# Start-up of the first FFN: sum of squares, splitting of early weight tiles and placement of the norm matmuls moved between ScalarE, VectorE, GpSimd and TensorE

A Trainium2 kernel in raw Bass, reviewed for correctness before it was run.

## The reference

~~~python
import math
import jax, jax.numpy as jnp
from jax import lax
import numpy as np
D_MODEL = 1024
BATCH = 1
SEQ = 512
DEPTH = 2
CHUNK = 64
N_HEADS_DN = 8
HEAD_DIM_DN = 128
KEY_WIDTH = N_HEADS_DN * HEAD_DIM_DN
SHORT_CONV = 4
CONV_CH = D_MODEL
DW_WIDTH = 31
D_FF = 2816
IN_COLS = 4 * KEY_WIDTH + 2 * N_HEADS_DN + 2 * CONV_CH + 2 * D_MODEL
EPS = 1e-6
kernel_name = 'hybrid_gdn_conformer_macaron_trunk'
def rmsnorm(x, w):
    xf = x.astype(jnp.float32)
    y = xf * lax.rsqrt(jnp.mean(xf * xf, axis=-1, keepdims=True) + EPS)
    return (y * w.astype(jnp.float32)).astype(x.dtype)
def l2norm(x):
    xf = x.astype(jnp.float32)
    return xf * lax.rsqrt(jnp.sum(xf * xf, axis=-1, keepdims=True) + EPS)
def swiglu(x, w_gate, w_up, w_down):
    return (jax.nn.silu(x @ w_gate) * (x @ w_up)) @ w_down
def causal_depthwise_conv(x, w):
    width = w.shape[0]
    return lax.conv_general_dilated(
        x, w[:, None, :].astype(x.dtype), window_strides=(1,),
        padding=[(width - 1, 0)], dimension_numbers=('NWC', 'WIO', 'NWC'),
        feature_group_count=x.shape[-1])
def gated_delta_chunked(q, k, v, g, beta):
    bsz, seq, heads, dk = q.shape
    dv = v.shape[-1]
    n_chunks = seq // CHUNK
    def to_chunks(t):
        return t.reshape(bsz, n_chunks, CHUNK, heads, -1).transpose(0, 3, 1, 2, 4)
    q, k, v = to_chunks(q), to_chunks(k), to_chunks(v)
    g = g.reshape(bsz, n_chunks, CHUNK, heads).transpose(0, 3, 1, 2)
    beta = beta.reshape(bsz, n_chunks, CHUNK, heads).transpose(0, 3, 1, 2)
    gc = jnp.cumsum(g, axis=-1)
    idx = jnp.arange(CHUNK)
    strict = idx[:, None] > idx[None, :]
    incl = idx[:, None] >= idx[None, :]
    diff = gc[..., :, None] - gc[..., None, :]
    decay_strict = jnp.exp(jnp.where(strict, diff, -jnp.inf))
    decay_incl = jnp.exp(jnp.where(incl, diff, -jnp.inf))
    kb = k * beta[..., None]
    m = jnp.einsum('bhnid,bhnjd->bhnij', kb, k) * decay_strict
    eye = jnp.eye(CHUNK, dtype=m.dtype)
    rhs = jnp.concatenate([v * beta[..., None], kb * jnp.exp(gc)[..., None]], axis=-1)
    sol = lax.linalg.triangular_solve(eye + m, rhs, left_side=True, lower=True)
    u, w = sol[..., :dv], sol[..., dv:]
    attn = jnp.einsum('bhnid,bhnjd->bhnij', q, k) * decay_incl
    g_last = gc[..., -1]
    qd = q * jnp.exp(gc)[..., None]
    kd = k * jnp.exp(g_last[..., None] - gc)[..., None]
    xs = tuple(jnp.moveaxis(t, 2, 0) for t in (u, w, qd, kd, attn, jnp.exp(g_last)))
    def step(state, inp):
        u_c, w_c, qd_c, kd_c, a_c, eg = inp
        v_new = u_c - jnp.einsum('bhck,bhkv->bhcv', w_c, state)
        o = jnp.einsum('bhck,bhkv->bhcv', qd_c, state) + jnp.einsum('bhij,bhjv->bhiv', a_c, v_new)
        state = state * eg[..., None, None] + jnp.einsum('bhck,bhcv->bhkv', kd_c, v_new)
        return state, o
    s0 = jnp.zeros((bsz, heads, dk, dv), jnp.float32)
    _, o = lax.scan(step, s0, xs)
    return o.transpose(1, 0, 3, 2, 4).reshape(bsz, seq, heads, dv)
def hybrid_mixer(h, w_in, qkv_conv_w, a_log, dt_bias, head_norm, w_a_out,
                 dw_conv_w, dw_conv_b, conv_norm, w_b_out, w_o):
    bsz, seq, _ = h.shape
    proj = h @ w_in
    bounds = np.cumsum([3 * KEY_WIDTH, KEY_WIDTH, N_HEADS_DN, N_HEADS_DN, 2 * CONV_CH]).tolist()
    qkv, g_out, a, b, glu, gates = jnp.split(proj, bounds, axis=-1)
    qkv = jax.nn.silu(causal_depthwise_conv(qkv, qkv_conv_w))
    q, k, v = jnp.split(qkv, 3, axis=-1)
    shp = (bsz, seq, N_HEADS_DN, HEAD_DIM_DN)
    q = l2norm(q.reshape(shp)) * (HEAD_DIM_DN ** -0.5)
    k = l2norm(k.reshape(shp))
    v = v.reshape(shp).astype(jnp.float32)
    beta = jax.nn.sigmoid(b.astype(jnp.float32))
    g = -jnp.exp(a_log.astype(jnp.float32)) * jax.nn.softplus(
        a.astype(jnp.float32) + dt_bias.astype(jnp.float32))
    o = gated_delta_chunked(q, k, v, g, beta)
    o = rmsnorm(o, head_norm) * jax.nn.silu(g_out.reshape(shp).astype(jnp.float32))
    y_a = o.reshape(bsz, seq, KEY_WIDTH).astype(h.dtype) @ w_a_out
    val, gt = jnp.split(glu, 2, axis=-1)
    c = val * jax.nn.sigmoid(gt)
    c = causal_depthwise_conv(c, dw_conv_w) + dw_conv_b
    c = jax.nn.silu(rmsnorm(c, conv_norm))
    y_b = c @ w_b_out
    gate_a, gate_b = jnp.split(gates, 2, axis=-1)
    merged = jax.nn.sigmoid(gate_a) * y_a + jax.nn.sigmoid(gate_b) * y_b
    return merged @ w_o
def setup_inputs(seed: int = 0) -> dict:
    key = jax.random.key(seed)
    ks = jax.random.split(key, 24)
    def nrm(k, shape, scale):
        return jax.random.normal(k, shape, jnp.float32) * scale
    def gain(k, shape):
        return 1.0 + 0.02 * jax.random.normal(k, shape, jnp.float32)
    dt = jnp.exp(jax.random.uniform(ks[9], (DEPTH, N_HEADS_DN), jnp.float32,
                                    minval=float(np.log(1e-3)), maxval=float(np.log(1e-1))))
    return {
        'x': nrm(ks[0], (BATCH, SEQ, D_MODEL), 1.0),
        'ffn1_norm': gain(ks[1], (DEPTH, D_MODEL)),
        'ffn1_w_gate': nrm(ks[2], (DEPTH, D_MODEL, D_FF), D_MODEL ** -0.5),
        'ffn1_w_up': nrm(ks[3], (DEPTH, D_MODEL, D_FF), D_MODEL ** -0.5),
        'ffn1_w_down': nrm(ks[4], (DEPTH, D_FF, D_MODEL), D_FF ** -0.5),
        'mix_norm': gain(ks[5], (DEPTH, D_MODEL)),
        'w_in': nrm(ks[6], (DEPTH, D_MODEL, IN_COLS), D_MODEL ** -0.5),
        'qkv_conv_w': nrm(ks[7], (DEPTH, SHORT_CONV, 3 * KEY_WIDTH), SHORT_CONV ** -0.5),
        'a_log': jnp.log(jax.random.uniform(ks[8], (DEPTH, N_HEADS_DN), jnp.float32,
                                            minval=1.0, maxval=16.0)),
        'dt_bias': dt + jnp.log(-jnp.expm1(-dt)),
        'head_norm': gain(ks[10], (DEPTH, HEAD_DIM_DN)),
        'w_a_out': nrm(ks[11], (DEPTH, KEY_WIDTH, D_MODEL), KEY_WIDTH ** -0.5),
        'dw_conv_w': nrm(ks[12], (DEPTH, DW_WIDTH, CONV_CH), DW_WIDTH ** -0.5),
        'dw_conv_b': nrm(ks[13], (DEPTH, CONV_CH), 0.02),
        'conv_norm': gain(ks[14], (DEPTH, CONV_CH)),
        'w_b_out': nrm(ks[15], (DEPTH, CONV_CH, D_MODEL), CONV_CH ** -0.5),
        'w_o': nrm(ks[16], (DEPTH, D_MODEL, D_MODEL), D_MODEL ** -0.5),
        'ffn2_norm': gain(ks[17], (DEPTH, D_MODEL)),
        'ffn2_w_gate': nrm(ks[18], (DEPTH, D_MODEL, D_FF), D_MODEL ** -0.5),
        'ffn2_w_up': nrm(ks[19], (DEPTH, D_MODEL, D_FF), D_MODEL ** -0.5),
        'ffn2_w_down': nrm(ks[20], (DEPTH, D_FF, D_MODEL), D_FF ** -0.5),
        'final_norm': gain(ks[21], (D_MODEL,)),
    }
def reference(x, ffn1_norm, ffn1_w_gate, ffn1_w_up, ffn1_w_down, mix_norm, w_in,
              qkv_conv_w, a_log, dt_bias, head_norm, w_a_out, dw_conv_w, dw_conv_b,
              conv_norm, w_b_out, w_o, ffn2_norm, ffn2_w_gate, ffn2_w_up, ffn2_w_down,
              final_norm):
    for l in range(DEPTH):
        x = x + 0.5 * swiglu(rmsnorm(x, ffn1_norm[l]), ffn1_w_gate[l], ffn1_w_up[l], ffn1_w_down[l])
        x = x + hybrid_mixer(rmsnorm(x, mix_norm[l]), w_in[l], qkv_conv_w[l], a_log[l], dt_bias[l],
                             head_norm[l], w_a_out[l], dw_conv_w[l], dw_conv_b[l], conv_norm[l],
                             w_b_out[l], w_o[l])
        x = x + 0.5 * swiglu(rmsnorm(x, ffn2_norm[l]), ffn2_w_gate[l], ffn2_w_up[l], ffn2_w_down[l])
    return rmsnorm(x, final_norm)
_drawn_inputs = setup_inputs
def setup_inputs(seed=0):
    import zlib
    import numpy as np
    out = dict(_drawn_inputs(seed))
    spreads = {}
    factors = {'ffn1_norm': 4.189,
     'mix_norm': 3.152,
     'head_norm': 24.451,
     'dw_conv_b': 11.435,
     'conv_norm': 36.358,
     'ffn2_norm': 15.62,
     'final_norm': 20.375}
    for name, (base, spread) in spreads.items():
        noise = np.random.default_rng([zlib.crc32(name.encode()), seed]).standard_normal(out[name].shape)
        drawn = base * np.exp(spread * noise) if base else spread * noise
        out[name] = __import__('jax').numpy.asarray(drawn.astype(out[name].dtype))
    for name, factor in factors.items():
        out[name] = (out[name] * factor).astype(out[name].dtype)
    return out
~~~

## The kernel before

This version passed the check below.

Parts that the change does not touch are left out, as marked.

~~~python
from contextlib import ExitStack
import numpy as np
import concourse.bass as bass
from concourse import mybir
from concourse.alu_op_type import AluOpType as ALU
P = 128
DEPTH, SEQ, D, FF, HEADS = 2, 512, 1024, 2816, 8
KT = D // P
FT = FF // P
NC = SEQ // P
TAPS, SC = 31, 4
CONV = TAPS + 1
EPS = 1e-6
SLOTS = 4
UNIT = KT * P
DSPLIT = [(0, 8), (8, 16), (16, 22)]
F32, F32R = mybir.dt.float32, mybir.dt.float32r
ACT = mybir.ActivationFunctionType
R_F1, R_D1, R_H, R_T, R_O, R_F2, R_D2, R_LAYER = 0, 11, 17, 29, 37, 39, 50, 56
V_F1, V_D1, V_H, V_T, V_O, V_F2, V_D2, V_LAYER = 0, 11, 17, 18, 24, 26, 37, 43
G_LAYER = 13
PRE = 3
C_Q, C_K, C_V, C_G, C_AB, C_VAL, C_GT, C_GA, C_GB = 0, D, 2 * D, 3 * D, 4 * D, 4 * D + 16, 5 * D + 16, 6 * D + 16, 7 * D + 16
PR_DW, PR_B, PR_CN, PR_F1, PR_MIX, PR_F2, PR_QKV, PR_N = 0, 31, 32, 33, 34, 35, 36, 48
I_ID, I_INCL, I_M1T, I_CAP, I_LV = 0, 1, 2, 3, 4
LEVELS = 6
N_CONST = I_LV + LEVELS
AB_V, AB_G = 15, 13
HS_G, HS_GC, HS_NEG, HS_BETA, HS_KD, HS_GL, HS_N = 0, 1, 2, 3, 4, 5, 6
# ... lines 30 to 46 left out
PE_ORDER = "H H gr kt H kk kq H so H H H x2t vt H H H xt0 y0 H H fb xy0".split()
# ... lines 48 to 52 left out
HALVES = 12
LATE = 6
assert PE_ORDER.count("H") == 6 * HALVES, PE_ORDER.count("H")
PE_STEPS = [x for x in PE_ORDER if x not in ("H", "so", "fb")]
PE_TAIL = ["so", "fb"]
DVE_STEPS = ["hs", "kT", "qT", "dmin", "skE", "rden", "bnk2", "neg", "NT", "x2T", "vT", "yd0", "attnT"]
# ... lines 59 to 62 left out
DVE_TAIL = ["og", "vE", "oF", "ohi", "olo"]
ACT_STEPS = ["thk", "thq", "XTI", "thv", "ksq", "eg", "decT", "kd", "n0", "n1"]
ACT_AFTER = [["n4", "sgc"], ["n2"], ["n3"], ["n5"], ["vs"], []]
# ... lines 66 to 68 left out
POOL_STEPS = ["qd", "rk"]
ACT_DENSE = ["q_raw", "q_tap", "k_raw", "k_tap", "v_raw", "v_tap", "g_th", "val", "gt_th"]
DVE_DENSE = ["dcol", "q1", "q2", "q3", "k1", "k2", "k3", "v1", "v2", "v3"]
def trunk(nc, x, ffn1_norm, ffn1_w_gate, ffn1_w_up, ffn1_w_down, mix_norm, w_in, qkv_conv_w, a_log,
# ... lines 73 to 75 left out
    with ExitStack() as ctx:
# ... lines 77 to 103 left out
        YD = sb("YD", [2 * P])
# ... lines 105 to 134 left out
        S, R, VN = (sb(n, [P]) for n in ("S", "R", "VN"))
# ... lines 136 to 167 left out
        bank = [ctx.enter_context(nc.psum_tensor(f"bank{i}", [P, SEQ], F32)) for i in range(8)]
        def sem(name):
            return ctx.enter_context(nc.semaphore(name))
# ... lines 171 to 253 left out
        X_TILES = 8 + 24 * DEPTH
# ... lines 255 to 264 left out
        NO = [(t, i) for t in (Y, dec, thv) for i in range(2)]
# ... lines 266 to 268 left out
        def _(sp):
            def x_tile(c):
                sp.dma_start(xin[c][:, :], x[0, c * P:(c + 1) * P, :]).then_inc(x_in[c], 16)
            w_in_v = w_in.rearrange("l (k p) c -> l p k c", p=P)
            def unit(Rd, own, mine, c, src, kts=KT):
                if mine is not None:
                    if mine is lo_g:
# ... lines 276 to 278 left out
                dst = raw[c % SLOTS][:, 0:kts * P].rearrange("p (k c) -> p k c", k=kts)
                sp.dma_start(dst, src).then_inc(raw_landed[c % SLOTS], 16)
            def ffn_units(l, w_gate, w_up, w_down, r_f, v_f, r_d, v_d):
                wg, wu, wd = (w.rearrange("l (k p) c -> l p k c", p=P) for w in (w_gate, w_up, w_down))
# ... lines 283 to 315 left out
            for l in range(DEPTH):
                ffn_units(l, ffn1_w_gate, ffn1_w_up, ffn1_w_down, R_F1, V_F1, R_D1, V_D1)
                head_cols = (C_Q, C_K, C_V, C_G, C_VAL, C_GT)
                def head_units(hd, Rd, G, c0, ts=range(6), every=False):
                    for t in ts:
                        free = (G, lo_g) if every or c0 + t >= 2 * SLOTS else (l * V_LAYER + V_H, lo_v)
                        unit(Rd, *free, c0 + t, w_in_v[l, :, :, ds(hd * P + head_cols[t], P)])
                G0 = l * G_LAYER - 1
                head_units(0, l * R_LAYER + R_H, G0, 0, range(SLOTS))
                sp.wait_ge(x_upd, l * 24 + 16)
                sp.dma_start(wab_raw[:, :, :], w_in_v[l, :, :, C_AB:C_AB + 16]).then_inc(wab_in, 16)
                sp.dma_start(alb[:, 0, :], a_log[ds(l, 1), :].broadcast_to([P, HEADS])).then_inc(wab_in, 16)
# ... lines 328 to 352 left out
            for c in range(NC):
                for half in range(2):
                    sp.wait_ge(fin_y, 2 * c + half + 1)
                    sp.dma_start(out[0, c * P:(c + 1) * P, half * 512:half * 512 + 512],
                                 raw[c][:, half * 512:half * 512 + 512]).then_inc(stored, 16)
            sp.wait_ge(stored, 16 * 2 * NC)
        @block.tensor
        def _(pe):
            def mm(o, a, b, start=True, stop=True, **kw):
                return nc.tensor.matmul(o, a, b, start=start, stop=stop, **kw)
            def three(bk, slot, kk, a_hi, a_lo, k, first, last, only=None):
                w = slice(kk * P, kk * P + P)
                r = None
                for j, (wt, at) in enumerate(((w_hi, a_hi), (w_hi, a_lo), (w_lo, a_hi))):
                    if only is None or only == j:
                        r = mm(bank[bk][:, :], wt[slot][:, w], at[:, k, :], start=first and j == 0, stop=last and j == 2)
                return r
            def norm_stats(rn, bk=6):
                pe.wait_ge(ssq_done, rn * 7 + 7)
                for c in range(NC):
                    m = mm(bank[bk][:, c:c + 1], ssq[:, c * P:c * P + P], ones[:, 0:1])
                m.then_inc(stat, 1)
            def norm_spread(nf, bk=7):
                pe.wait_ge(rs_done, nf + 1)
                for c in range(NC):
                    m = nc.tensor.transpose(bank[bk][:, c * P:c * P + P], whole(nrm[:, 1, c:c + 1]), ident)
                m.then_inc(bc, 1)
            def params(l, bk):
                pe.wait_ge(par_in, l * 160 + 160)
                for k in range(KT):
                    m = nc.tensor.transpose(bank[bk + k // 4][:, k % 4 * P:k % 4 * P + P], prow[:, k * P:k * P + P], ident)
                m.then_inc(par_t, 1)
            def ffn(l, w, r_f, v_f, r_d, v_d, nrm_i, nf, base_upd):
                def unit(i, c, first=False):
                    pe.wait_ge(lo_v, l * (V_LAYER * 4) + i * 4 + (v_f * 4 + c + 1 + SLOTS))
                    pe.wait_ge((gs_done, ub_done)[c % 2], l * (2 * FT) + i * 2 + (w * FT + c // 2 + 1))
                    for k in range(KT):
                        if first:
                            pe.wait_ge(hx_done, l * 24 + (w * 16 + k + 1))
                        m = three(c, c, k, h_hi, h_lo, k, k == 0, k == KT - 1)
                    m.then_inc(used, 1)
                for c in range(4):
                    if l == 0 and w == 0:
                        pe.wait_ge(x_upd, c + 1)
                    unit(0, c, c == 0)
                    if c == 1:
                        if l == 0 and w == 0:
                            pe.wait_ge(x_upd, KT)
                        norm_stats(l * 3 + nrm_i)
                    if c == 2:
                        norm_spread(nf)
                with pe.Fori(0, FT // 2 - 1) as i:
                    for c in range(4):
                        unit(i + 1, c)
                if w == 0 and l == 0:
                    params(0, 6)
                elif w == 1 and l < DEPTH - 1:
                    params(l + 1, 6)
                with pe.Fori(0, 2) as i:
                    for j in range(4):
                        pe.wait_ge(x_upd, l * 24 + i * 4 + (base_upd + j - 1))
                        for q in range(3):
                            c = 3 * j + q
                            pe.wait_ge(lo_v, l * (V_LAYER * 4) + i * 12 + (v_d * 4 + c + 1 + SLOTS))
                            a, b = DSPLIT[q]
                            for k in range(a, b):
                                if j == 0:
                                    pe.wait_ge(actlo_done, l * (2 * FT) + (w * FT + k + 1))
                                m = three(4 + j % 2, c % SLOTS, k - a, act_hi, act_lo, k, k == 0, k == FT - 1)
                            m.then_inc(used, 1)
            pe.wait_ge(ident_in, 16)
            pe.wait_ge(init, 4)
            pe.wait_ge(f1_in, 16)
            nc.tensor.transpose(bank[7][:, 0:KT], f1r[0:KT, :], cst[0:KT, I_ID, 0:KT]).then_inc(f1_t, 1)
            for c in range(NC):
                pe.wait_ge(x_in[c], 16)
                for n in range(KT):
# ... lines 430 to 435 left out
            for l in range(DEPTH):
# ... lines 437 to 453 left out
                def dense_half(s, Rg, c0, rd):
                    t, part = divmod(s, HALVES)
                    slot = (c0 + t) % SLOTS
                    if part == 0:
                        if rd == l * 8 and t < SLOTS:
                            pe.wait_ge(lo_v, l * (V_LAYER * 4) + (V_H * 4 + t + 1 + SLOTS))
                        else:
                            pe.wait_ge(lo_g[slot], (Rg + ((c0 + t) // SLOTS + 1)) * 16)
# ... lines 462 to 621 left out
                def first_unit(c):
                    if c < 2 * SLOTS:
                        pe.wait_ge(lo_g[c % SLOTS], (G0 + (12 + c // SLOTS + 1)) * 16)
                    else:
                        pe.wait_ge(lo_v, l * (V_LAYER * 4) + (V_T * 4 + c - 2 * SLOTS + 1 + SLOTS))
                for m_ in range(PRE):
                    c = 2 * PRE + m_
# ... lines 629 to 652 left out
                N = KT - PRE
                with pe.Fori(0, N) as i:
                    for c in range(4):
                        pe.wait_ge(lo_v, l * (V_LAYER * 4) + i * 4 + ((V_T + 1) * 4 + c + 1 + SLOTS))
                        pe.wait_ge(t_done, l * (2 * PRE) + 4)
                        if c < 2:
# ... lines 659 to 665 left out
                with pe.Fori(0, 2) as i:
                    for j in range(4):
                        pe.wait_ge(lo_v, l * (V_LAYER * 4) + i * 4 + (V_O * 4 + j + 1 + SLOTS))
                        pe.wait_ge(x_upd, l * 24 + i * 4 + (16 + j - 1))
                        for k in range(KT):
                            if j == 0:
# ... lines 672 to 685 left out
        def _(act):
            def hi(Rd, c, residue=False):
                act.wait_ge(raw_landed[c % SLOTS], Rd * 16 + 16 * (c // SLOTS + 1))
                act.wait_ge(used, Rd * 4 + (c + 1))
                nc.scalar.activation(w_hi[c % SLOTS][:, :], raw[c % SLOTS][:, :], ACT.Copy).then_inc(hi_done, 1)
                if residue:
                    negative(c)
            def negative(c):
                nc.scalar.activation(w_lo[c % SLOTS][:, :], raw[c % SLOTS][:, :], ACT.Copy, scale=-1.0).then_inc(neg_done, 1)
            def square_x(rn, m, upd):
                act.wait_ge(x_upd, upd)
                if m >= 3:
                    act.wait_ge(ssq_done, rn * 7 + (m - 2))
                dst = ssq if m == 0 else sqb[m % 2]
                nc.scalar.activation(dst[:, :], xT[:, m, :], ACT.Square).then_inc(sq_done, 1)
            def norm_hi(l, ks):
                for k in ks:
                    act.wait_ge(hf_done, l * 8 + (k + 1))
                    nc.scalar.activation(g_hi[:, k, :], hb[k % 4][:, :], ACT.Copy).then_inc(ghi_done, 1)
            def x_hi(k, row):
                nc.scalar.activation(h_hi[:, k, :], xT[:, k, :], ACT.Copy, scale=pcol[:, k, row:row + 1]).then_inc(hhi_done, 1)
            def ffn(l, w, r_f, r_d, nrm_i, upd0):
                end = w == 1 and l == DEPTH - 1
# ... lines 709 to 713 left out
                            nc.scalar.activation(sg_f[c // 2][:, :], sg_f[c // 2][:, :], ACT.Silu).then_inc(silu_done, 1)
                        hi(Rd, c + 4)
                for i in range(2):
                    for c in range(12):
                        last = i == 1 and c == 11
                        if not last and not (end and i == 1 and c >= 8):
                            hi(l * R_LAYER + (r_d + 3 * i), c + 4)
                        if c % 3 == 2:
                            m = 4 * i + c // 3
                            square_x(l * 3 + nrm_i + 1, m, l * 24 + (upd0 + m + 1))
                            if not end:
                                if m == 0 and (w == 1 or l == 0):
                                    act.wait_ge(par_norm, l + w + 1)
                                x_hi(m, PR_MIX if w == 0 else PR_F1)
                        if last and not end:
                            hi(l * R_LAYER + (r_d + 3 * i), c + 4)
            act.dma_start(cst[:, 0:1, :], consts[:, 0:1, :]).then_inc(ident_in, 16)
            act.dma_start(f1r[0:KT, :], ffn1_norm[0].rearrange("(k p) -> k p", p=P)).then_inc(f1_in, 16)
            hi(0, 0)
            act.wait_ge(f1_done, 1)
            for k in range(KT):
                if k == KT - 1:
                    act.wait_ge(x_upd, 1)
                else:
                    act.wait_ge(xt_done, k + 2)
                src = xT[:, KT - 1, :] if k == KT - 1 else bank[k + 1][:, :]
                nc.scalar.activation(h_hi[:, k, :], src, ACT.Copy, scale=f1c[:, k:k + 1]).then_inc(hhi_done, 1)
                if k == 0:
                    hi(0, 1)
            for k in range(KT - 1):
                act.wait_ge(hx_done, k + 1)
                nc.scalar.activation(xT[:, k, :], bank[k + 1][:, :], ACT.Copy).then_inc(x_upd, 1)
                if k in (0, 2):
                    hi(0, 2 + k // 2)
            act.wait_ge(x_upd, KT)
            for m in range(KT):
                dst = ssq if m == 0 else x_sq[:, m, :]
                nc.scalar.activation(dst[:, :], xT[:, m, :], ACT.Square).then_inc(sq_done, 1)
            for l in range(DEPTH):
                ffn(l, 0, R_F1, R_D1, 0, 8)
                act.wait_ge(wab_in, l * 64 + 64)
                nc.scalar.activation(wab_hi[:, :, :], wab_raw[:, :, :], ACT.Copy).then_inc(abhi_done, 1)
                def ab_first():
                    act.wait_ge(ab_v, l * AB_V + 4)
                    nc.scalar.activation(abw[:, 1, :, :], abw[:, 1, :, :], ACT.Exp, scale=-1.0).then_inc(ab_a, 1)
                    nc.scalar.activation(abw[:, 5, :, :].rearrange("p h c -> p c h"), ab[:, :, 8:16], ACT.Tanh, scale=0.5).then_inc(ab_a, 1)
                    nc.scalar.activation(alb[:, 0, :], alb[:, 0, :], ACT.Exp).then_inc(ab_a, 1)
                def ab_exps():
                    act.wait_ge(ab_v, l * AB_V + AB_G + 1)
                    act.wait_ge(ab_pe, l * 3 + 3)
                    nc.scalar.activation(abw[:, 2, :, :], hsc[:, :, HS_GC, :], ACT.Exp).then_inc(ab_a, 1)
                    nc.scalar.activation(hsc[:, :, HS_KD, :], abw[:, 0, :, :], ACT.Exp).then_inc(ab_a, 1)
                    nc.scalar.activation(hsc[:, :, HS_GL, :], abw[:, 3, :, :], ACT.Exp).then_inc(ab_a, 1)
                def dense_steps(t, Rd, c0, rd):
                    if rd == l * 8:
                        act.wait_ge(scaled, l * 6 + t + 1)
                    else:
                        act.wait_ge(used, Rd * 4 + (c0 + t + 1 + SLOTS))
                    if rd == l * 8 and t == 3:
                        act.wait_ge(hlo_g, l * 4 + 4)
                        act.wait_ge(hlo_v, l * 4 + 4)
                    bk = bank[6 + t % 2]
                    if rd is None:
                        if t == 0:
                            act.wait_ge(ve_dn.sem, ve_dn.after(l * 8 + 7, "vT"))
# ... lines 779 to 781 left out
                    elif t < 3:
                        n, dst, acc = (("q", q_raw, qa), ("k", k_raw, ka), ("v", v_raw, va))[t]
                        act.wait_ge(ve_ds.sem, ve_ds.after(rd - 1, f"{n}3"))
                        nc.scalar.activation(dst[:, SC - 1:], bk[:, :], ACT.Copy).then_inc(*ac_ds.step(f"{n}_raw"))
                        act.wait_ge(ve_dn.sem, ve_dn.after(rd - 1, f"{n}T"))
                        if n == "v":
# ... lines 788 to 797 left out
                    else:
                        act.wait_ge(ve_sg.sem, ve_sg.after(rd, "sg"))
                        nc.scalar.activation(gth[:, :], bk[:, :], ACT.Tanh, scale=0.5).then_inc(*ac_ds.step("gt_th"))
                def c_square(m, last=False):
                    act.wait_ge(taps, l * (8 * CONV) + (m + 2) * CONV)
                    if m >= 3:
                        act.wait_ge(csq_done, l * 7 + (m - 2))
                    dst = csum if m == 0 else csq[m % 2]
                    nc.scalar.activation(dst[:, :], c_all[:, m, :], ACT.Square).then_inc(cf_done, 1)
                def first_head(dense):
                    Rd, c0, rd = dense
# ... lines 809 to 945 left out
                N = KT - PRE
# ... lines 947 to 973 left out
        def _(dve):
            tt, ts, stt = nc.vector.tensor_tensor, nc.vector.tensor_scalar, nc.vector.scalar_tensor_tensor
            def lo(Rd, Vd, c):
                dve.wait_ge(hi_done, Rd * 4 + (c + 1))
                tt(w_lo[c % SLOTS][:, :], raw[c % SLOTS][:, :], w_hi[c % SLOTS][:, :].bitcast(F32), ALU.subtract).then_inc(lo_v, 1)
            def norm_factor(nf, bk=6):
                dve.wait_ge(stat, nf + 1)
                ts(nrm[:, 0, :], bank[bk][:, 0:NC], 1.0 / D, EPS, ALU.mult, ALU.add).then_inc(var_done, 1)
            def norm_h(l, ks):
                for k in ks:
# ... lines 984 to 988 left out
                    if k and k % 2 == 0:
                        dve.wait_ge(ghi_done, l * 8 + k)
                        tt(g_lo[:, k - 1, :], hb[(k - 1) % 4][:, :], g_hi[:, k - 1, :].bitcast(F32), ALU.subtract).then_inc(hlo_v, 1)
            def add_x(m, Rd, c, upd, scale, bk):
                dve.wait_ge(used, Rd * 4 + (c + 1 + SLOTS))
                stt(out=xT[:, m, :], in0=bank[bk][:, :], scalar=scale, in1=xT[:, m, :], op0=ALU.mult, op1=ALU.add).then_inc(x_upd, 1)
            def x_rest(k, row, nh):
                dve.wait_ge(hhi_done, nh * 8 + (k + 1))
                stt(out=h_lo[:, k, :], in0=xT[:, k, :], scalar=pcol[:, k, row:row + 1], in1=h_hi[:, k, :].bitcast(F32),
                    op0=ALU.mult, op1=ALU.subtract).then_inc(hx_done, 1)
            def params(l, bk):
                dve.wait_ge(par_t, l + 2)
# ... lines 1001 to 1007 left out
                dve.wait_ge(par_done, l + 1)
            def ffn(l, w, r_f, v_f, r_d, v_d, nrm_i, nf, row):
                end = w == 1 and l == DEPTH - 1
                norm_factor(nf)
                dve.wait_ge(bc, nf + 1)
                nc.vector.tensor_copy(ssq[:, :], bank[7][:, :]).then_inc(rinv_done, 1)
                with dve.Fori(0, FT // 2) as i:
                    Rd, Vd = l * R_LAYER + i + r_f, l * V_LAYER + i + v_f
                    for c in range(4):
# ... lines 1017 to 1019 left out
                        if c % 2 == 0:
                            dve.wait_ge(rinv_done, l * 2 + (w + 1))
                            tt(sg_f[f][:, :], bank[c][:, :], ssq[:, :], ALU.mult).then_inc(gs_done, 1)
                        else:
                            tt(a_f[f][:, :], bank[c][:, :], ssq[:, :], ALU.mult).then_inc(ub_done, 1)
                            dve.wait_ge(ub_done, n + (1 + 2))
                            dve.wait_ge(silu_done, n + 1)
# ... lines 1027 to 1029 left out
                            dve.wait_ge(acthi_done, n + 1)
                            tt(act_lo[:, i * 2 + f, :], a_f[f][:, :], act_hi[:, i * 2 + f, :].bitcast(F32), ALU.subtract).then_inc(actlo_done, 1)
                        lo(Rd, Vd, c + 4)
                if w == 0 and l == 0:
# ... lines 1034 to 1037 left out
                    for c in range(12):
                        if not (i == 1 and c >= 8) or (not end and c < 10 + w):
                            lo(l * R_LAYER + (r_d + 3 * i), None, c + 4)
                        if c % 3 == 2:
                            m = 4 * i + c // 3
                            add_x(m, l * R_LAYER + (r_d + 3 * i), c, None, 0.5, 4 + (c // 3) % 2)
                            if not end:
                                x_rest(m, PR_MIX if w == 0 else PR_F1, l * 3 + (1 if w == 0 else 3))
                        if i == 1 and c == 11 and not end:
                            lo(l * R_LAYER + (r_d + 3 * i), None, c + 3 + w)
            nc.vector.memset(ones[:, :], 1.0).then_inc(init, 1)
            nc.vector.memset(pw[:, 0, :], -0.5).then_inc(init, 1)
            nc.vector.memset(pw[:, 1, :], 0.5).then_inc(init, 1)
            nc.vector.memset(prow[:, :], 0.0).then_inc(init, 1)
            dve.wait_ge(f1_t, 1)
            nc.vector.tensor_copy(f1c[:, :], bank[7][:, 0:KT]).then_inc(f1_done, 1)
            lo(0, None, 0)
            dve.wait_ge(xt_done, 1)
            nc.vector.tensor_copy(xT[:, KT - 1, :], bank[0][:, :]).then_inc(x_upd, 1)
            dve.wait_ge(f1_done, 1)
            for k in range(KT):
                dve.wait_ge(hhi_done, k + 1)
                if k == KT - 1:
                    dve.wait_ge(x_upd, 1)
                src = xT[:, KT - 1, :] if k == KT - 1 else bank[k + 1][:, :]
                stt(out=h_lo[:, k, :], in0=src, scalar=f1c[:, k:k + 1], in1=h_hi[:, k, :].bitcast(F32),
                    op0=ALU.mult, op1=ALU.subtract).then_inc(hx_done, 1)
                if k == 3:
                    lo(0, None, 1)
            for c in range(2, 4):
                lo(0, None, c)
            for l in range(DEPTH):
                ffn(l, 0, R_F1, V_F1, R_D1, V_D1, 0, l * 4, PR_F1)
                norm_factor(l * 4 + 1, 2)
                for r in (q_raw, k_raw, v_raw):
                    nc.vector.memset(r[:, 0:SC - 1], 0.0)
                nc.vector.memset(c_raw[:, 0:TAPS - 1], 0.0).then_inc(init, 1)
                dve.wait_ge(bc, l * 4 + 2)
                nc.vector.tensor_copy(ssq[:, :], bank[3][:, :]).then_inc(mrinv_done, 1)
                dve.wait_ge(mrinv_done, l + 1)
                n = [0]
                def scale(t):
                    dve.wait_ge(used, (l * R_LAYER + R_H) * 4 + (t + 1 + SLOTS))
                    bk = bank[6 + t % 2]
                    tt(bk[:, :], bk[:, :], ssq[:, :], ALU.mult).then_inc(scaled, 1)
                def ab_step(ins):
                    n[0] += 1
                    ins.then_inc(ab_v, 1)
                    dve.wait_ge(ab_v, l * AB_V + n[0])
                def columns(rd, hd):
                    dve.wait_ge(ve_ds.sem, ve_ds.after(rd - 1, "v3"))
                    dve.wait_ge(ac_ds.sem, ac_ds.after(rd - 1, "v_tap"))
                    ts(dcol[:, :], pcol[:, hd, :], 1.0, None, ALU.mult).then_inc(*ve_ds.step("dcol"))
                    dve.wait_ge(ve_ds.sem, ve_ds.after(rd, "dcol"))
                def conv_tap(rd, t, j):
                    n_, src, acc = (("q", q_raw, qa), ("k", k_raw, ka), ("v", v_raw, va))[t]
                    if j == 0:
                        dve.wait_ge(ac_ds.sem, ac_ds.after(rd, f"{n_}_tap"))
# ... lines 1096 to 1098 left out
                    stt(out=acc[:, :], in0=src[:, j:j + SEQ], scalar=dcol[:, w:w + 1], in1=acc[:, :],
                        op0=ALU.mult, op1=ALU.add).then_inc(*ve_ds.step(f"{n_}{j + 1}"))
                def gate_product(rd):
                    dve.wait_ge(ac_ds.sem, ac_ds.after(rd, "g_th"))
                    dve.wait_ge(ac_dn.sem, ac_dn.after(rd - 1, "sgc"))
                    stt(out=sgn[:, :], in0=gth[:, :], scalar=1.0, in1=bank[7][:, :], op0=ALU.add, op1=ALU.mult).then_inc(*ve_sg.step("sg"))
                scale(0)
                lo(l * R_LAYER + R_H, None, SLOTS - 1)
                dve.wait_ge(wab_in, l * 64 + 64)
                dve.wait_ge(abhi_done, l + 1)
                tt(wab_lo[:, :, :], wab_raw[:, :, :], wab_hi[:, :, :].bitcast(F32), ALU.subtract).then_inc(ablo_done, 1)
                ts(hnh[:, :], hnw[:, :], 0.5, None, ALU.mult).then_inc(hn_done, 1)
                columns(l * 8, 0)
# ... lines 1112 to 1135 left out
                ab_step(tt(s2, sv, sv, ALU.mult))
                ts(po, s2, 1.0 / 17, 1.0 / 15, ALU.mult, ALU.add).then_inc(ab_h, 1)
                hcount = 1
                for q in (13, 11, 9, 7, 5, 3, 1):
                    dve.wait_ge(ab_h, l * 17 + hcount)
                    tt(po, po, s2, ALU.mult).then_inc(ab_h, 1)
                    dve.wait_ge(ab_h, l * 17 + hcount + 1)
                    ts(po, po, 1.0 / q, None, ALU.add).then_inc(ab_h, 1)
                    hcount += 2
                dve.wait_ge(ab_h, l * 17 + hcount)
# ... lines 1146 to 1155 left out
                def ab_sums():
# ... lines 1157 to 1160 left out
                    dve.wait_ge(ab_h, l * 17 + 17)
                    tt(abw[:, 0, :, :], abw[:, 3, :, :], hsc[:, :, HS_GC, :], ALU.subtract).then_inc(ab_v, 1)
                    dve.wait_ge(ab_a, l * 6 + 6)
                    ts(hsc[:, :, HS_NEG, :], abw[:, 2, :, :], -1.0, None, ALU.mult).then_inc(ab_v, 1)
# ... lines 1165 to 1170 left out
                def head(dense, hn, rn, before=True):
# ... lines 1172 to 1174 left out
                    def long_tap(j, rn, hn):
                        src, acc = c_raw[:, min(j, TAPS - 1):min(j, TAPS - 1) + SEQ], cacc[j % 2]
                        if j == 0:
                            dve.wait_ge(ve_cr.sem, ve_cr.after(rn, "craw"))
                            ts(acc[:, :], src, ncol[:, 0:1], ncol[:, PR_B:PR_B + 1], ALU.mult, ALU.add).then_inc(taps, 1)
                        elif j == 1:
                            ts(acc[:, :], src, ncol[:, 1:2], None, ALU.mult).then_inc(taps, 1)
# ... lines 1182 to 1349 left out
                def c_silu(k):
                    dve.wait_ge(cth_done, l * 8 + (k + 1))
                    stt(out=hb[k % 4][:, :], in0=cth[k % 2][:, :], scalar=1.0, in1=hb[k % 4][:, :], op0=ALU.add, op1=ALU.mult).then_inc(cp_done, 1)
                def c_rest(k):
                    dve.wait_ge(chi_done, l * 8 + (k + 1))
                    tt(c_lo[:, k, :], hb[k % 4][:, :], c_hi[:, k, :].bitcast(F32), ALU.subtract).then_inc(clo_v, 1)
                def gated(n):
                    dve.wait_ge(used, Rt * 4 + (2 * PRE + n + 1 + SLOTS))
                    dve.wait_ge(gate_done, (l + 1) * (2 * PRE))
                    stt(out=mg[:, n, :], in0=mg[:, n, :], scalar=1.0, in1=bank[n][:, :], op0=ALU.add, op1=ALU.mult).then_inc(t_done, 1)
                dve.wait_ge(stat, l * 4 + 3)
                ts(nrm[:, 0, :], bank[5][:, 8:8 + NC], 1.0 / D, EPS, ALU.mult, ALU.add).then_inc(var_done, 1)
                tail("og", last)
                lo(Rt, None, 8)
# ... lines 1364 to 1383 left out
                for n in range(1, 2 * PRE):
# ... lines 1385 to 1387 left out
                    if n >= PRE:
                        dve.wait_ge(t_done, l * (2 * PRE) + (n + 1))
                        tt(mg[:, n - PRE, :], mg[:, n - PRE, :], mg[:, n, :], ALU.add).then_inc(mg_done, 1)
                N = KT - PRE
                def mg_rest(k):
                    dve.wait_ge(mghi_done, l * 8 + (k + 1))
                    tt(mg_lo[:, k, :], mg[:, k, :], mg_hi[:, k, :].bitcast(F32), ALU.subtract).then_inc(mglo_v, 1)
                def gates(m, last=False):
                    Rd = l * R_LAYER + m + (R_T + 3)
                    n = l * (2 * N) + m * 2
                    for c in range(4):
# ... lines 1399 to 1401 left out
                        if c >= 2:
# ... lines 1403 to 1405 left out
                            stt(out=(t0, t1)[c - 2][:, :], in0=(thA, thB)[c - 2][:, :], scalar=1.0, in1=bank[c][:, :],
                                op0=ALU.add, op1=ALU.mult).then_inc(ta_done, 1)
                        if c == 3:
                            dve.wait_ge(ta_done, n + 4)
                            tt(mg[:, m + PRE, :], t0[:, :], t1[:, :], ALU.add).then_inc(mg_done, 1)
                        lo(Rd, None, c + 4)
                with dve.Fori(0, N - 1) as m:
# ... lines 1413 to 1429 left out
                    stt(out=raw[c][:, cols], in0=bank[n % 2][:, :], scalar=nrm[:, 1, c:c + 1], in1=prow[:, cols],
                        op0=ALU.mult, op1=ALU.mult).then_inc(fin_y, 1)
        @block.gpsimd
        def _(pool):
            tt = nc.gpsimd.tensor_tensor
            for s_, n_ in ((lo_v, SLOTS), (used, SLOTS), (gs_done, 2), (ub_done, 2), (th_done, 2), (ta_done, 2),
                           (par_t, 1), (taps, CONV), (mg_done, 1)):
                pool.sem_inc(s_, n_)
            for st in (pe_dn, ve_dn, ac_dn, po_dn, pe_tl, ve_tl, ac_tl, po_tl, ac_ds, ve_ds, ve_sg, ve_cr):
                pool.sem_inc(st.sem, len(st.names))
            def lo(Rd, G, c):
                pool.wait_ge(neg_done, G * 4 + (c + 1))
                pool.sem_inc(neg_seen, 1)
                pool.dma_start(out=w_lo[c % SLOTS][:, :].bitcast(F32), in_=raw[c % SLOTS][:, :], accum_op=ALU.add).then_inc(lo_g[c % SLOTS], 16)
            def sum_squares(done, sums, n, base, ms=None):
                for m in ms or range(1, n + 1):
                    pool.wait_ge(done, base * 8 + (m + 1))
                    if m > 1:
                        pool.wait_ge(sums, base * n + (m - 1))
                    tt(ssq[:, :], ssq[:, :], sqb[m % 2][:, :], ALU.add).then_inc(sums, 1)
            def inverse_root(nf):
                pool.wait_ge(var_done, nf + 1)
                tt(nrm[:, 1, :], nrm[:, 0, :], pw[:, 0, :], ALU.pow).then_inc(rs_done, 1)
            def h_rest(l, k):
                pool.wait_ge(ghi_done, l * 8 + (k + 1))
                tt(g_lo[:, k, :], hb[k % 4][:, :], g_hi[:, k, :].bitcast(F32), ALU.subtract).then_inc(hlo_g, 1)
            pool.wait_ge(init, 4)
            for m in range(1, KT):
                pool.wait_ge(sq_done, m + 1)
                if m > 1:
                    pool.wait_ge(ssq_done, m - 1)
                tt(ssq[:, :], ssq[:, :], x_sq[:, m, :], ALU.add).then_inc(ssq_done, 1)
            for l in range(DEPTH):
                inverse_root(l * 4)
                Rh = l * R_LAYER + R_H
                sum_squares(sq_done, ssq_done, KT - 1, l * 3 + 1)
                inverse_root(l * 4 + 1)
                def c_sum(m):
                    pool.wait_ge(cf_done, l * 8 + (m + 1))
                    if m > 1:
                        pool.wait_ge(csq_done, l * 7 + (m - 1))
                    tt(csum[:, :], csum[:, :], csq[m % 2][:, :], ALU.add).then_inc(csq_done, 1)
                def head(Rd, G, c0, rn, before=True, gates=False):
                    def ac(n):
                        pool.wait_ge(ac_dn.sem, ac_dn.after(rn, n))
                    def ve(n):
                        pool.wait_ge(ve_dn.sem, ve_dn.after(rn, n))
                    if rn is not None:
                        if before:
                            pool.wait_ge(pe_dn.sem, pe_dn.after(rn, "gr"))
                            square_sum(rn - 1)
                        ac("eg")
                        ve("neg")
                        tt(qd[:, :], qd[:, :], qT[:, :], ALU.mult).then_inc(*po_dn.step("qd"))
                        if before:
                            mean_root(rn - 1)
                        tt(sm[:, 3, :], sm[:, 0, :], pw[:, 1, :], ALU.pow).then_inc(*po_dn.step("rk"))
                        lo(Rd, G, c0 + 3)
                    for t in range(4):
# ... lines 1489 to 1495 left out
                def square_sum(rn):
                    pool.wait_ge(ac_dn.sem, ac_dn.after(rn, "qsq"))
                    pool.wait_ge(ac_tl.sem, ac_tl.after(rn, "osq"))
                    tt(attn[:, :], attn[:, :], NT[:, :], ALU.add).then_inc(*po_tl.step("sum"))
                def mean_root(rn):
                    pool.wait_ge(ve_tl.sem, ve_tl.after(rn, "vE"))
                    tt(sm[:, 5, :], sm[:, 4, :], pw[:, 0, :], ALU.pow).then_inc(*po_tl.step("rs"))
                Gh = l * G_LAYER - 1
# ... lines 1504 to 1517 left out
                for k in range(0, KT, 2):
                    pool.wait_ge(chi_done, l * 8 + (k + 1))
                    tt(c_lo[:, k, :], hb[k % 4][:, :], c_hi[:, k, :].bitcast(F32), ALU.subtract).then_inc(clo_g, 1)
                for k in range(0, KT, 2):
                    pool.wait_ge(mghi_done, l * 8 + (k + 1))
                    tt(mg_lo[:, k, :], mg[:, k, :], mg_hi[:, k, :].bitcast(F32), ALU.subtract).then_inc(mglo_g, 1)
                sum_squares(sq_done, ssq_done, KT - 1, l * 3 + 2)
                inverse_root(l * 4 + 3)
                sum_squares(sq_done, ssq_done, KT - 1, l * 3 + 3)
            inverse_root(4 * DEPTH)
_INS = ["x", "ffn1_norm", "ffn1_w_gate", "ffn1_w_up", "ffn1_w_down", "mix_norm", "w_in", "qkv_conv_w", "a_log",
        "dt_bias", "head_norm", "w_a_out", "dw_conv_w", "dw_conv_b", "conv_norm", "w_b_out", "w_o", "ffn2_norm",
        "ffn2_w_gate", "ffn2_w_up", "ffn2_w_down", "final_norm"]
def kernel(**inputs):
# ... lines 1532 to 1535 left out
    for name in _INS + ["consts"]:
        a = constants() if name == "consts" else np.ascontiguousarray(inputs[name])
        arrays[f"in_{name}"] = a
        args.append(nc.dram_tensor(f"in_{name}", a.shape, mybir.dt.from_np(a.dtype), kind="ExternalInput").ap())
    out = nc.dram_tensor("out_x", (1, SEQ, D), F32, kind="ExternalOutput").ap()
# ... lines 1541 to 1543 left out
~~~

## The change

The change shortens the start of the trunk, before the first FFN reaches its steady loop. ScalarE squares blocks of x in between its copies out of PSUM, one block behind, instead of after all of them. VectorE adds the squares, and GpSimd, now free, makes the hi/lo split of weight tile 1. TensorE runs the first norm's statistics after unit 2 and spreads the factor halfway through unit 3, so that the wait for the root is hidden behind matmuls.

~~~diff
--- before.py
+++ after.py
@@ -382,25 +382,29 @@
                 for k in range(KT):
                     m = nc.tensor.transpose(bank[bk + k // 4][:, k % 4 * P:k % 4 * P + P], prow[:, k * P:k * P + P], ident)
                 m.then_inc(par_t, 1)
             def ffn(l, w, r_f, v_f, r_d, v_d, nrm_i, nf, base_upd):
-                def unit(i, c, first=False):
+                def unit(i, c, first=False, spread=False):
                     pe.wait_ge(lo_v, l * (V_LAYER * 4) + i * 4 + (v_f * 4 + c + 1 + SLOTS))
                     pe.wait_ge((gs_done, ub_done)[c % 2], l * (2 * FT) + i * 2 + (w * FT + c // 2 + 1))
                     for k in range(KT):
                         if first:
                             pe.wait_ge(hx_done, l * 24 + (w * 16 + k + 1))
+                        if spread and k == KT // 2:
+                            norm_spread(nf)
                         m = three(c, c, k, h_hi, h_lo, k, k == 0, k == KT - 1)
                     m.then_inc(used, 1)
+                begin = l == 0 and w == 0
                 for c in range(4):
-                    if l == 0 and w == 0:
+                    if begin:
                         pe.wait_ge(x_upd, c + 1)
-                    unit(0, c, c == 0)
-                    if c == 1:
-                        if l == 0 and w == 0:
-                            pe.wait_ge(x_upd, KT)
+                    unit(0, c, c == 0, begin and c == 3)
+                    if begin and c == 2:
+                        pe.wait_ge(x_upd, KT)
+                        norm_stats(0)
+                    if not begin and c == 1:
                         norm_stats(l * 3 + nrm_i)
-                    if c == 2:
+                    if not begin and c == 2:
                         norm_spread(nf)
                 with pe.Fori(0, FT // 2 - 1) as i:
                     for c in range(4):
                         unit(i + 1, c)
@@ -737,19 +741,21 @@
                 else:
                     act.wait_ge(xt_done, k + 2)
                 src = xT[:, KT - 1, :] if k == KT - 1 else bank[k + 1][:, :]
                 nc.scalar.activation(h_hi[:, k, :], src, ACT.Copy, scale=f1c[:, k:k + 1]).then_inc(hhi_done, 1)
-                if k == 0:
-                    hi(0, 1)
+            def square_first(m):
+                act.wait_ge(x_upd, min(m + 2, KT))
+                dst = ssq if m == 0 else x_sq[:, m, :]
+                nc.scalar.activation(dst[:, :], xT[:, m, :], ACT.Square).then_inc(sq_done, 1)
             for k in range(KT - 1):
                 act.wait_ge(hx_done, k + 1)
                 nc.scalar.activation(xT[:, k, :], bank[k + 1][:, :], ACT.Copy).then_inc(x_upd, 1)
-                if k in (0, 2):
+                if k:
+                    square_first(k - 1)
+                if k in (1, 3):
                     hi(0, 2 + k // 2)
-            act.wait_ge(x_upd, KT)
-            for m in range(KT):
-                dst = ssq if m == 0 else x_sq[:, m, :]
-                nc.scalar.activation(dst[:, :], xT[:, m, :], ACT.Square).then_inc(sq_done, 1)
+            square_first(KT - 2)
+            square_first(KT - 1)
             for l in range(DEPTH):
                 ffn(l, 0, R_F1, R_D1, 0, 8)
                 act.wait_ge(wab_in, l * 64 + 64)
                 nc.scalar.activation(wab_hi[:, :, :], wab_raw[:, :, :], ACT.Copy).then_inc(abhi_done, 1)
@@ -1061,12 +1067,20 @@
                     dve.wait_ge(x_upd, 1)
                 src = xT[:, KT - 1, :] if k == KT - 1 else bank[k + 1][:, :]
                 stt(out=h_lo[:, k, :], in0=src, scalar=f1c[:, k:k + 1], in1=h_hi[:, k, :].bitcast(F32),
                     op0=ALU.mult, op1=ALU.subtract).then_inc(hx_done, 1)
-                if k == 3:
-                    lo(0, None, 1)
-            for c in range(2, 4):
-                lo(0, None, c)
+            def sum_first(m):
+                dve.wait_ge(sq_done, m + 1)
+                if m > 1:
+                    dve.wait_ge(ssq_done, m - 1)
+                tt(ssq[:, :], ssq[:, :], x_sq[:, m, :], ALU.add).then_inc(ssq_done, 1)
+            dve.wait_ge(lo_v, SLOTS + 2)
+            lo(0, None, 2)
+            sum_first(1)
+            sum_first(2)
+            lo(0, None, 3)
+            for m in range(3, KT):
+                sum_first(m)
             for l in range(DEPTH):
                 ffn(l, 0, R_F1, V_F1, R_D1, V_D1, 0, l * 4, PR_F1)
                 norm_factor(l * 4 + 1, 2)
                 for r in (q_raw, k_raw, v_raw):
@@ -1453,13 +1467,14 @@
             def h_rest(l, k):
                 pool.wait_ge(ghi_done, l * 8 + (k + 1))
                 tt(g_lo[:, k, :], hb[k % 4][:, :], g_hi[:, k, :].bitcast(F32), ALU.subtract).then_inc(hlo_g, 1)
             pool.wait_ge(init, 4)
-            for m in range(1, KT):
-                pool.wait_ge(sq_done, m + 1)
-                if m > 1:
-                    pool.wait_ge(ssq_done, m - 1)
-                tt(ssq[:, :], ssq[:, :], x_sq[:, m, :], ALU.add).then_inc(ssq_done, 1)
+            pool.wait_ge(raw_landed[1], 16)
+            pool.wait_ge(hi_done, 1)
+            nc.gpsimd.tensor_copy(w_hi[1][:, :], raw[1][:, :]).then_inc(hi_done, 1)
+            pool.wait_ge(hi_done, 2)
+            pool.wait_ge(lo_v, SLOTS + 1)
+            tt(w_lo[1][:, :], raw[1][:, :], w_hi[1][:, :].bitcast(F32), ALU.subtract).then_inc(lo_v, 1)
             for l in range(DEPTH):
                 inverse_root(l * 4)
                 Rh = l * R_LAYER + R_H
                 sum_squares(sq_done, ssq_done, KT - 1, l * 3 + 1)
~~~

## The check

The check is the build for the chip, then a run in the instruction-level simulator with its race detector on. The run must end, and the outputs must be finite and agree with the reference within bounds. The ways it can end:

A. it passes
B. a data race: two accesses to the same memory (SBUF, PSUM or DRAM) that nothing orders, a PSUM bank conflict among them
C. a semaphore race: a wait that different increments can meet, or an increment or clear that is not ordered with a wait and can change what the wait sees
D. deadlock or hang: instructions wait on each other for ever, whether the build finds the cycle, the simulator stops, or the run times out
E. NaN or inf turns up in an output or on the way
F. wrong values: finite, but they differ from the reference by more than the check allows
G. a read of memory that was never written or still holds another tile's data, or an access out of bounds
H. the build refuses the kernel: no space, an operand or instruction that the hardware rules do not allow, or a check of the builder such as low-precision accumulation
I. the chip stops the program with an error

## The review, before the run

**`hi_done`, the riskiest place.** Before the change only ScalarE incremented it, so the count always named the tile. Now the increments are:
- ScalarE `hi(0, 0)`.
- GpSimd `nc.gpsimd.tensor_copy(w_hi[1][:, :], raw[1][:, :]).then_inc(hi_done, 1)`.
- ScalarE `hi(0, 2)` at k = 1 and `hi(0, 3)` at k = 3.

GpSimd waits for 1 before its copy, so tile 0 precedes tile 1. It then uses `pool.wait_ge(hi_done, 2)` to learn that its own copy has landed.

Whether `hi(0, 2)` can come first depends on what ScalarE waits for:
- `raw_landed[2]` at 16, which is a different DMA.
- `used` at 3, already met by the preset of 4.
- `hx_done` at 2, from VectorE's `h_lo` loop, which rests on `hhi_done`, `f1_done` and `x_upd`.
- `x_upd` at 2, from VectorE's copy and ScalarE's own.

None of these passes through GpSimd's copy. The old `lo(0, None, 1)` inside VectorE's loop is gone, and `dve.wait_ge(lo_v, SLOTS + 2)` stands after that loop.

So the value 2 can be {tile 0, tile 1} or {tile 0, tile 2}. In the second case the subtraction may read `w_hi[1]` before the copy has completed. Program order on GpSimd does not make up for this, because the wait is there precisely to observe completion. Likely timing favours the copy: it can start once `raw[1]` lands, while ScalarE still has eight scaled copies to do. Nothing enforces that order.

**Other waits on `hi_done`.** VectorE's `lo(0, None, 0)` waits for 1, and GpSimd increments only after that value, so it is safe. `lo(0, None, 2)` waits for 3 after `lo_v` reached 6, so it is sound provided GpSimd's own wait was.

**`lo_v`.** The preset is 4 and VectorE's tile 0 makes 5. GpSimd waits for `SLOTS + 1` and makes 6. VectorE waits for `SLOTS + 2`, then makes 7 and 8. This chain is totally ordered. TensorE's units 0 to 3 wait for 5, 6, 7 and 8.

**`ssq` and `ssq_done`.** ScalarE writes `ssq` at m = 0. `sum_first(1)` waits for `sq_done` at 2, and later sums wait for the previous `ssq_done`. The total is 7, which `norm_stats(0)` needs. GpSimd's later sums follow `sq_done` of the next norm, which follows VectorE's `add_x`, so the change of writer is ordered.

**`x_upd` and squares.** VectorE's block 7 gives 1, and ScalarE has already waited for it. ScalarE's copy of block m gives m + 2. `min(m + 2, KT)` is therefore right for every m, and 8 covers block 7.

**PSUM.** Banks 6 and 7 still hold x blocks 5 and 6 until ScalarE copies them. TensorE waits for `x_upd` at 8 before `norm_stats(0)`, and `norm_spread` comes later. Unit 0 has waited for all eight `hx_done`, so VectorE's reads are over. The spread interrupts the open group in bank 3 but writes bank 7. The Trainium skill's PSUM page limits a `first_mm` clear to the written bank, so bank 3's sum survives.

**Deadlock.** Statistics are issued before unit 3. VectorE's `norm_factor` needs only `stat`, GpSimd's root needs `var_done`, and unit 3 at k = 4 needs `rs_done`. VectorE then waits for `bc`, which unit 3 supplies. No cycle exists.

**Reuse of `raw[1]`, `w_hi[1]` and `w_lo[1]`.** Both TensorE's read and the next overwrite follow `lo_v` at 6 or `used` at 6, so they come after GpSimd's subtraction.

**Dtypes and numerics.** GpSimd already subtracts `bitcast(F32)` operands for the residues. Its copy writes the same `w_hi` tile type as ScalarE did. The order of the square sums is unchanged.

Least trust: `pool.wait_ge(hi_done, 2)`.

A 0.17, B 0.07, C 0.69, D 0.02, E 0.01, F 0.01, G 0.01, H 0.02, I 0.00

Forecast: C

## The result

The version failed with a semaphore race.

~~~text
SemaphoreRace: Activation (I-9997) increments semaphore 114:hi_done from 2 to 3 and is not ordered after Pool (I-17344)'s wait for it >= 2, which can be met by Pool (I-17342) (incremented it to 2) and also by this update: on hardware the wait may pass after either.
~~~

## The repair

A later version passed the same check. Against the failing version:

~~~diff
--- before.py
+++ after.py
@@ -746,18 +746,19 @@
                 act.wait_ge(x_upd, min(m + 2, KT))
                 dst = ssq if m == 0 else x_sq[:, m, :]
                 nc.scalar.activation(dst[:, :], xT[:, m, :], ACT.Square).then_inc(sq_done, 1)
             for k in range(KT - 1):
                 act.wait_ge(hx_done, k + 1)
                 nc.scalar.activation(xT[:, k, :], bank[k + 1][:, :], ACT.Copy).then_inc(x_upd, 1)
                 if k:
                     square_first(k - 1)
                 if k in (1, 3):
+                    act.wait_ge(lo_v, SLOTS + 2)
                     hi(0, 2 + k // 2)
             square_first(KT - 2)
             square_first(KT - 1)
             for l in range(DEPTH):
                 ffn(l, 0, R_F1, R_D1, 0, 8)
                 act.wait_ge(wab_in, l * 64 + 64)
                 nc.scalar.activation(wab_hi[:, :, :], wab_raw[:, :, :], ACT.Copy).then_inc(abhi_done, 1)
                 def ab_first():
                     act.wait_ge(ab_v, l * AB_V + 4)
~~~

## Why

**The fault.** `hi_done` counts finished tiles and does not say which tile finished. Before the change only ScalarE raised it at start-up, in the order of tiles 0, 1, 2, 3, so a count of 2 meant tiles 0 and 1. The change takes tile 1 away from ScalarE and gives it to GpSimd. The two engines now raise the same semaphore, and nothing orders the second increment against the third.

GpSimd runs these lines:

`nc.gpsimd.tensor_copy(w_hi[1][:, :], raw[1][:, :]).then_inc(hi_done, 1)`
`pool.wait_ge(hi_done, 2)`

The wait is meant to show that GpSimd's own copy is complete. ScalarE meanwhile reaches `if k in (1, 3):` and calls `hi(0, 2 + k // 2)`, which at k = 1 is tile 2. Its waits are `raw_landed[2]` at 16, `used` at 3 (the preset is 4), `hx_done` at 2 and `x_upd` at 2. None of them depends on the copy of tile 1.

In the simulated run the order was the intended one:
- ScalarE's `hi(0, 0)` took the count from 0 to 1; GpSimd's `pool.wait_ge(hi_done, 1)` forces this to be first.
- GpSimd's copy took it from 1 to 2. This is the tool's "Pool (I-17342) (incremented it to 2)".
- ScalarE's second increment, tile 2 at k = 1, took it "from 2 to 3". This is I-9997.

The code equally allows ScalarE's increment to come second. The count is then 2 with tiles 0 and 2, and the wait passes without the copy. That is the tool's "can be met by Pool (I-17342) (incremented it to 2) and also by this update".

**The repair.** The one added line is `act.wait_ge(lo_v, SLOTS + 2)` before `hi(0, 2 + k // 2)`. `SLOTS + 2` is 6. The preset gives 4 and VectorE's `lo(0, None, 0)` gives 5. GpSimd's subtraction, which waits for 5, gives 6. VectorE's next increment stands behind `dve.wait_ge(lo_v, SLOTS + 2)`, so only that subtraction can make the sixth.

The subtraction follows `pool.wait_ge(hi_done, 2)` in GpSimd's stream. Tile 2's increment therefore comes after that wait, and only GpSimd's copy can bring the count to 2. This cures the fault: the order that lets the wait pass early is no longer possible. It does not merely quiet the checker.

The line runs at k = 1 and at k = 3. The first pass does the work. At k = 3 the value is already reached, and ScalarE's tile 3 follows its tile 2 anyway.

No cycle appears. GpSimd's subtraction needs `raw_landed[1]`, ScalarE's earlier `hi(0, 0)` and VectorE's `lo(0, None, 0)`, which precedes VectorE's `h_lo` loop. The passing run agrees.

The repair leaves alone the moved squares, VectorE's `sum_first`, the later `norm_stats(0)` and the spread inside unit 3. The same check passes with them in place, so they play no part in the fault.

A separate semaphore for GpSimd's copy would also remove the ambiguity, if the counts that later waits on `hi_done` expect were adjusted to match (not run).

**Not settled.** The report stops at the possible order. No run shows the subtraction reading an incomplete `w_hi[1]`, or a wrong output. The time ScalarE loses by waiting is not shown either.

## On a chip

The wait could pass early on a chip if ScalarE finished tile 2 before GpSimd's copy of tile 1; the code allows this, and the Trainium skill's DMA page says that transfers on one queue need not complete in issue order, so `raw[1]` may land late. Harm would follow only if the subtraction then read `w_hi[1]` before the copy had landed. The skill's GPSIMD page describes stale reads across different cores, while here each core reads the partitions it wrote itself, so nothing shown establishes wrong values.

## The review in hindsight

The review was right in both letter and line. The deciding step was to list every increment of `hi_done` with its engine, then list what `hi(0, 2)` waits for and see that "None of these passes through GpSimd's copy". From that it wrote down the two sets that make 2, "{tile 0, tile 1} or {tile 0, tile 2}", which is the tool's message in other words. It also noticed that likely timing favours the copy, and did not accept timing as an order.

One sentence is weaker than the rest: "Program order on GpSimd does not make up for this, because the wait is there precisely to observe completion." That gives the purpose of the wait and does not show that a read without it would be stale. The copy and the subtraction cover the same partitions, so each GpSimd core reads its own writes, a case the GPSIMD page does not call unsafe. The forecast did not depend on this, since the check objects to the ambiguous wait itself.

## What to carry to other kernels

When one step of a counted sequence moves to another engine, its semaphore stops naming the step unless other waits keep the increments in order. For every wait on that semaphore, list the increments that could make up the value and look for a line that excludes the unwanted sets.
A favourable order in the simulator is not enough: this run took the intended order and was still refused. Either make the later incrementer wait for something that follows the ambiguous wait, as the repair does with `lo_v`, or (not run) give the moved step its own semaphore and recount the waits on the old one. Then list the sets again, and check that the added wait closes no cycle.
